# A change to a kernel

A Trainium2 kernel in Tile. Each change is traced through the code before it is run; then its result is given, and at the end why.

## The inputs

From the reference program:

~~~python
D_MODEL = 1024
BATCH = 1
SEQ = 512
DEPTH = 1
HGRN_HEADS = 8
HGRN_DK = 128
HGRN_DV = D_MODEL // HGRN_HEADS
HGRN_KEY_WIDTH = HGRN_HEADS * HGRN_DK
HGRN_WIDTH = HGRN_HEADS * HGRN_DV
HGRN_CHUNK = 64
HYENA_WIDTH = D_MODEL
HYENA_SHORT = 3
HYENA_BANDS = 16
HYENA_EMB = 1 + 2 * HYENA_BANDS
HYENA_FILTER_HIDDEN = 64
HYENA_MIN_DECAY = -math.log(1e-2) / 1.5
HYENA_MAX_DECAY = -math.log(1e-2) / 0.3
PEER_HEADS = 8
PEER_NKEYS = 128
PEER_EXPERTS = PEER_NKEYS * PEER_NKEYS
PEER_QDIM = 256
PEER_TOPK = 16
PEER_TOKEN_BLOCK = 128
N_BRANCHES = 2
IN_SPLITS = (HGRN_KEY_WIDTH, 2 * HGRN_KEY_WIDTH, 3 * HGRN_KEY_WIDTH,
             3 * HGRN_KEY_WIDTH + HGRN_WIDTH, 3 * HGRN_KEY_WIDTH + 2 * HGRN_WIDTH,
             3 * HGRN_KEY_WIDTH + 2 * HGRN_WIDTH + 3 * HYENA_WIDTH)
IN_COLS = 3 * HGRN_KEY_WIDTH + 2 * HGRN_WIDTH + 3 * HYENA_WIDTH + N_BRANCHES * D_MODEL
RMS_EPS = 1e-6
kernel_name = "hgrn2_hyena_peer_hybrid_block"
~~~

The reference program's inputs, by name, type and shape:

~~~text
x: float32 [1, 512, 1024]
norm_mix_g: float32 [1, 1024]
w_in: float32 [1, 1024, 10240]
hgrn_lb_logits: float32 [2, 1024]
hgrn_norm_g: float32 [1, 128]
hyena_conv_w: float32 [1, 3, 3072]
hyena_conv_b: float32 [1, 3072]
filt_w1: float32 [1, 33, 64]
filt_b1: float32 [1, 64]
filt_freq1: float32 [1, 64]
filt_w2: float32 [1, 64, 64]
filt_b2: float32 [1, 64]
filt_freq2: float32 [1, 64]
filt_w3: float32 [1, 64, 2048]
filt_decay: float32 [1, 2048]
hyena_bias: float32 [1, 1024]
w_branch_a: float32 [1, 1024, 1024]
w_branch_b: float32 [1, 1024, 1024]
w_out: float32 [1, 1024, 1024]
norm_ffn_g: float32 [1, 1024]
peer_w_q: float32 [1, 1024, 2048]
peer_subkeys: float32 [1, 8, 2, 128, 128]
peer_u: float32 [1, 16384, 1024]
peer_v: float32 [1, 16384, 1024]
norm_final_g: float32 [1024]
~~~

## The kernel

This version passes the check below.

~~~python
import math
from contextlib import ExitStack
import numpy as np
import concourse.bass as bass
import concourse.tile as tile
from concourse import mybir
F32 = mybir.dt.float32
F32R = mybir.dt.float32r
I32 = mybir.dt.int32
U32 = mybir.dt.uint32
U8 = mybir.dt.uint8
AF = mybir.ActivationFunctionType
ALU = mybir.AluOpType
AX = mybir.AxisListType
PSUM = bass.MemoryType.PSUM
DRAM = bass.MemoryType.DRAM
P = 128
L = 512
D = 1024
KB = D // P
TB = L // P
HEADS = 8
NK = 128
TOPK = 16
EPS = 1e-6
LEVELS = (128, 64, 32, 16, 8, 4, 2)
PAIRS = [(a, b) for a in range(TOPK) for b in range(TOPK) if (a + 1) * (b + 1) <= TOPK]
NPAIR = len(PAIRS)
NEG = -3.0e38
VEC = {}
_o = 0
for _n, _w in (("g_mix", 8), ("lb0", 8), ("lb1", 8), ("hg", 1), ("cw0", 24), ("cw1", 24), ("cw2", 24),
               ("cb", 24), ("hbias", 8), ("f_b1", 1), ("f_q1", 1), ("f_b2", 1), ("f_q2", 1), ("negt", 4),
               ("kscale", 1)):
    VEC[_n] = (_o, _w)
    _o += _w
NVEC = _o
_c2 = (np.array([2 * math.pi - 6.28125], np.float32).view(np.uint32) & np.uint32(0xFFFFF000)).view(np.float32)[0]
TWO_PI = (6.28125, float(_c2), float(2 * math.pi - 6.28125 - float(_c2)))
PI_IN = float(np.float32(3.1415925))
class Ctx:
    pass
def weave(main, fill, per):
    spent = 0.0
    for c in main:
        spent += c or 0.0
        while spent >= per:
            spent -= per
            next(fill, None)
    for _ in fill:
        pass
def mixed(main, fill, n):
    for i, c in enumerate(main):
        yield c
        if i % n == n - 1:
            next(fill, None)
    yield from fill
def run(gen):
    for _ in gen:
        pass
def split(nc, hi, lo, src, eng=None):
    nc.scalar.copy(hi, src)
    return (eng or nc.vector).tensor_sub(lo, src, hi).ins
def mm3(nc, out, terms, stop=True):
    n = len(terms)
    for i, ((ah, al), (bh, bl)) in enumerate(terms):
        nc.tensor.matmul(out, ah, bh, start=(i == 0), stop=False)
        nc.tensor.matmul(out, ah, bl, start=False, stop=False)
        nc.tensor.matmul(out, al, bh, start=False, stop=(stop and i == n - 1))
def vcol(C, name, i=0, n=1):
    o, w = VEC[name]
    return C.vec[:, o + i : o + i + n]
def log_table(C, after=None):
    if after is None:
        return C.nc.scalar.preload_act_table_set("natural_log_exp_and_others").ins
    with C.tc.issue_after(after):
        return C.nc.scalar.preload_act_table_set("natural_log_exp_and_others").ins
def rstd_from(C, out, ms, scale):
    C.nc.scalar.activation(out, ms, AF.Ln, scale=scale, bias=C.eps)
    C.nc.scalar.activation(out, out, AF.Exp, scale=-0.5)
def load_w(C, src, shape, tag="", eng=None):
    nc = C.nc
    raw = C.wraw.tile(shape, F32, name="wraw" + tag)
    nc.sync.dma_start(raw, src)
    hi = C.whi.tile(shape, F32R, name="whi" + tag)
    lo = C.whi.tile(shape, F32R, name="wlo" + tag)
    split(nc, hi, lo, raw, eng)
    return hi, lo
def proj(C, src, xh, xl, eng=None):
    hi, lo = load_w(C, src, [P, KB, P], eng=eng)
    ps = C.ps_mm.tile([P, L], F32, name="ps_mm")
    mm3(C.nc, ps, [((hi[:, k], lo[:, k]), (xh[:, k], xl[:, k])) for k in range(KB)])
    return ps
def block_kernel(tc, a, stop=None):
    nc = tc.nc
    with ExitStack() as ctx:
        const = ctx.enter_context(tc.tile_pool(name="const", bufs=1))
        ident = const.tile([P, P], F32, name="ident")
        ones = const.tile([P, P], F32, name="ones")
        nc.vector.memset(ones, 1.0)
        vec = const.tile([P, NVEC], F32, name="vec")
        nc.scalar.dma_start(vec, a["vec"])
        nc.scalar.dma_start(ident, a["ident"])
        epsc = const.tile([P, 1], F32, name="epsc")
        nc.vector.memset(epsc, EPS)
        C = Ctx()
        C.nc, C.tc, C.a, C.ident, C.ones, C.vec, C.eps, C.stop = nc, tc, a, ident, ones, vec, epsc, stop
        C.outer = ctx
        dp = ctx.enter_context(tc.tile_pool(name="dram", bufs=1, space=DRAM))
        C.Gd = dp.tile([12, P, P * 32], F32, name="Gd")
        C.hd = dp.tile([L, D], F32, name="hd")
        mh, ml = mixer(C)
        with ExitStack() as pctx:
            peer(C, pctx, mh, ml)
def mixer(C):
    nc, tc, a = C.nc, C.tc, C.a
    wctx = C.wctx = ExitStack()
    C.wraw = wctx.enter_context(tc.tile_pool(name="wraw", bufs=3))
    C.whi = wctx.enter_context(tc.tile_pool(name="whi", bufs=2))
    C.ps_mm = wctx.enter_context(tc.tile_pool(name="ps_mm", bufs=3, space=PSUM))
    C.ps_x = wctx.enter_context(tc.tile_pool(name="ps_x", bufs=5, space=PSUM))
    xctx = ExitStack()
    xp = xctx.enter_context(tc.tile_pool(name="xp", bufs=1))
    xh = xp.tile([P, KB, L], F32R, name="xh")
    xl = xp.tile([P, KB, L], F32R, name="xl")
    with tc.tile_pool(name="norm", bufs=1) as np_, tc.tile_pool(name="norm2", bufs=3) as n2:
        xT = np_.tile([P, KB, L], F32, name="xT")
        ss = C.ps_x.tile([P, L], F32, name="ps_x")
        for k in range(KB):
            nc.sync.dma_start(xT[:, k], a["xT"][:, k])
            sq = n2.tile([P, L], F32, name="sq")
            nc.scalar.activation(sq, xT[:, k], AF.Square)
            nc.tensor.matmul(ss, C.ones, sq, start=(k == 0), stop=(k == KB - 1))
        rs = np_.tile([P, L], F32, name="rs")
        rstd_from(C, rs, ss, 1.0 / D)
        for k in range(KB):
            xn = n2.tile([P, L], F32, name="xn")
            nc.vector.scalar_tensor_tensor(xn, xT[:, k], vcol(C, "g_mix", k), rs, op0=ALU.mult, op1=ALU.mult)
            split(nc, xh[:, k], xl[:, k], xn, nc.gpsimd if k % 2 else None)
    rctx = ExitStack()
    branch = rctx.enter_context(tc.tile_pool(name="branch", bufs=1, side="right"))
    C.yb = mg = branch.tile([P, KB, L], F32, name="yb")
    with ExitStack() as c2:
        hyena(C, c2, xh, xl)
    if C.stop == "hyena":
        nc.sync.dma_start(a["dbg"], C.yb)
    with tc.tile_pool(name="gb", bufs=1) as cp, tc.tile_pool(name="gw", bufs=4) as w2:
        yh = cp.tile([P, KB, L], F32R, name="yh")
        yl = cp.tile([P, KB, L], F32R, name="yl")
        gts = []
        for k in range(KB):
            split(nc, yh[:, k], yl[:, k], C.yb[:, k], nc.gpsimd)
        for db in range(KB + 2):
            if db < KB:
                ps = proj(C, a["w_in"][72 + db], xh, xl)
                gt = w2.tile([P, L], F32, name="gt")
                nc.scalar.activation(gt, ps, AF.Sigmoid)
                gts.append(gt)
            if db >= 2:
                ps = proj(C, a["w_b"][db - 2], yh, yl)
                nc.vector.tensor_mul(mg[:, db - 2], ps, gts[db - 2])
    ap = rctx.enter_context(tc.tile_pool(name="branch_a", bufs=1, side="right"))
    ya = ap.tile([P, KB, L], F32, name="ya")
    ga = ap.tile([P, KB, L], F32, name="ga")
    with ExitStack() as c2:
        hgrn(C, c2, xh, xl, ya, ga)
    if C.stop == "hgrn":
        nc.sync.dma_start(a["dbg"], ya)
    xctx.close()
    C.woctx = ExitStack()
    wo = C.wo = C.woctx.enter_context(tc.tile_pool(name="wo", bufs=1))
    mh = wo.tile([P, KB, L], F32R, name="mgh")
    ml = wo.tile([P, KB, L], F32R, name="mgl")
    C.wos = []
    with tc.tile_pool(name="yah", bufs=1) as yp, tc.tile_pool(name="gwa", bufs=2) as w2:
        yh = yp.tile([P, KB, L], F32R, name="yah")
        yl = yp.tile([P, KB, L], F32R, name="yal")
        for k in range(KB):
            split(nc, yh[:, k], yl[:, k], ya[:, k], nc.gpsimd if k % 2 else None)
        nc.scalar.activation(ga, ga, AF.Sigmoid)
        for db in range(KB):
            ps = proj(C, a["w_a"][db], yh, yl)
            t = w2.tile([P, L], F32, name="gt")
            nc.vector.tensor_mul(t, ps, ga[:, db])
            nc.vector.tensor_add(t, t, mg[:, db])
            split(nc, mh[:, db], ml[:, db], t)
            if db >= 2:
                load_wo(C, wo, db - 2)
    rctx.close()
    return mh, ml
def load_wo(C, pool, c):
    nc = C.nc
    if c % 2 == 0:
        C.wos.append((pool.tile([P, KB, 2 * P], F32R, name=f"woh{c}"), pool.tile([P, KB, 2 * P], F32R, name=f"wol{c}")))
    hi, lo = C.wos[c // 2]
    o = (c % 2) * P
    raw = C.wraw.tile([P, KB, P], F32, name="wraw")
    nc.sync.dma_start(raw, C.a["w_o"][c])
    split(nc, hi[:, :, o : o + P], lo[:, :, o : o + P], raw, nc.gpsimd if c % 2 else None)
def reverse(ap):
    step, n = ap.ap[1]
    return bass.AP(ap.tensor, ap.offset + step * (n - 1), [ap.ap[0], [-step, n]])
def hyena(C, ctx, xh, xl):
    nc, tc, a = C.nc, C.tc, C.a
    cp = ctx.enter_context(tc.tile_pool(name="hyc", bufs=1))
    w2 = ctx.enter_context(tc.tile_pool(name="hyw", bufs=2))
    HC = 256
    FH = 64
    NJ = HC // P
    H = L // 2
    def conv(dst, blk):
        ps = proj(C, a["w_in"][40 + blk], xh, xl, nc.gpsimd if blk % 2 else None)
        nc.scalar.activation(dst, ps, AF.Identity, scale=vcol(C, "cw1", blk), bias=vcol(C, "cb", blk))
        nc.vector.scalar_tensor_tensor(dst[:, 1:], ps[:, : L - 1], vcol(C, "cw0", blk), dst[:, 1:], op0=ALU.mult, op1=ALU.add)
        nc.vector.scalar_tensor_tensor(dst[:, : L - 1], ps[:, 1:], vcol(C, "cw2", blk), dst[:, : L - 1], op0=ALU.mult, op1=ALU.add)
    dft = {}
    hid2 = cp.tile([FH, L], F32, name="hid2")
    alt = cp.tile([1, H + 2], F32R, name="alt")
    altc = cp.tile([P, 1], F32R, name="altc")
    def setup(once):
        for name, w in (("ce", H + 2), ("so", H), ("co", H), ("se", H), ("coT", H), ("soT", H + 2)):
            hi = cp.tile([P, 2, w], F32R, name=name + "h")
            lo = cp.tile([P, 2, w], F32R, name=name + "l")
            for t in range(2):
                raw = once.tile([P, L], F32, name="dftraw", tag="ow", bufs=3)[:, :w]
                nc.scalar.dma_start(raw, a[name][:, t])
                split(nc, hi[:, t], lo[:, t], raw)
            dft[name] = (hi, lo)
        raw = once.tile([P, L], F32, name="dftraw", tag="ow", bufs=3)
        nc.scalar.dma_start(raw[:1, : H + 2], a["alt"])
        nc.scalar.dma_start(raw[:, H + 2 : H + 3], a["altc"])
        nc.scalar.copy(alt, raw[:1, : H + 2])
        nc.scalar.copy(altc, raw[:, H + 2 : H + 3])
        zT = w2.tile([P, L], F32, name="zT", tag="x1")[:33]
        nc.scalar.dma_start(zT, a["zT"])
        fw1 = once.tile([33, FH], F32, name="fw1")
        nc.scalar.dma_start(fw1, a["f_w1"])
        fw2 = once.tile([FH, FH], F32, name="fw2")
        nc.scalar.dma_start(fw2, a["f_w2"])
        def sine_layer(dst, ps, b, q):
            arg = once.tile([P, L], F32, name="arg", tag="ow", bufs=3)[:FH]
            kf = once.tile([P, L], F32, name="kf", tag="ow", bufs=3)[:FH]
            nc.vector.tensor_scalar(arg, ps, vcol(C, b)[:FH], vcol(C, q)[:FH], op0=ALU.add, op1=ALU.mult)
            MAGIC = 1.5 * 2.0**23
            nc.vector.tensor_scalar(kf, arg, 1.0 / (2 * math.pi), MAGIC, op0=ALU.mult, op1=ALU.add)
            nc.vector.tensor_scalar(kf, kf, -MAGIC, None, op0=ALU.add)
            for c in TWO_PI:
                nc.vector.scalar_tensor_tensor(arg, kf, -c, arg, op0=ALU.mult, op1=ALU.add)
            nc.vector.tensor_scalar(arg, arg, PI_IN, -PI_IN, op0=ALU.min, op1=ALU.max)
            nc.scalar.activation(dst, arg, AF.Sin)
        hid1 = w2.tile([P, L], F32, name="hid1", tag="vv")[:FH]
        ps = C.ps_x.tile([P, L], F32, name="ps_x")
        nc.tensor.matmul(ps[:FH], fw1, zT, start=True, stop=True)
        sine_layer(hid1, ps[:FH], "f_b1", "f_q1")
        ps = C.ps_x.tile([P, L], F32, name="ps_x")
        nc.tensor.matmul(ps[:FH], fw2, hid1, start=True, stop=True)
        sine_layer(hid2, ps[:FH], "f_b2", "f_q2")
    def ft(dst, mat, fb, src, mid=None):
        mh, ml = dft[mat]
        sl = slice(fb * P, fb * P + P)
        mm3(nc, dst, [((mh[:, t, sl], ml[:, t, sl]), (src[0][:, t], src[1][:, t])) for t in range(2)], stop=mid is None)
        if mid is not None:
            nc.tensor.matmul(dst, alt[:, sl], mid[0], start=False, stop=False)
            nc.tensor.matmul(dst, alt[:, sl], mid[1], start=False, stop=True)
    def nyquist(dst, src, mid):
        for t in range(2):
            nc.tensor.matmul(dst, altc, src[0][:, t], start=(t == 0), stop=False)
            nc.tensor.matmul(dst, altc, src[1][:, t], start=False, stop=False)
        nc.tensor.matmul(dst, alt[:, 0:1], mid[0], start=False, stop=False)
        nc.tensor.matmul(dst, alt[:, 0:1], mid[1], start=False, stop=True)
    def psum(w=HC):
        return C.ps_x.tile([P, L], F32, name="ps_x")[:, :w]
    def hl(pool, shape, name, **kw):
        tag = kw.pop("tag", name)
        return (pool.tile(shape, F32R, name=name + "h", tag=tag + "h", **kw),
                pool.tile(shape, F32R, name=name + "l", tag=tag + "l", **kw))
    for half in range(D // HC):
        x0 = cp.tile([P, NJ, L], F32, name="x0")
        u = cp.tile([P, NJ, L], F32, name="u")
        us = hl(cp, [P, 2, HC], "us")
        ud = hl(cp, [P, 2, HC], "ud")
        um = hl(cp, [1, HC], "um")
        for j in range(NJ):
            cb = half * NJ + j
            x1 = w2.tile([P, L], F32, name="x1")
            vv = w2.tile([P, L], F32, name="vv")
            conv(x1, 8 + cb)
            conv(vv, 16 + cb)
            uj = u[:, j]
            nc.vector.tensor_mul(uj, vv, x1)
            sd = w2.tile([P, 2, H], F32, name="sd")
            rev = reverse(uj[:, H + 1 :])
            nc.scalar.copy(sd[:, :, 0:1], uj[:, None, 0:1].to_broadcast([P, 2, 1]))
            nc.vector.tensor_add(sd[:, 0, 1:], uj[:, 1:H], rev)
            nc.vector.tensor_sub(sd[:, 1, 1:], uj[:, 1:H], rev)
            pt = psum(L)
            for q in range(2):
                for t in range(2):
                    nc.tensor.transpose(pt[:, (2 * q + t) * P : (2 * q + t + 1) * P], sd[:, q, t * P : t * P + P], C.ident)
            js = slice(j * P, j * P + P)
            for q, dst in enumerate((us, ud)):
                split(nc, dst[0][:, :, js], dst[1][:, :, js], pt[:, q * HC : q * HC + HC].rearrange("p (t c) -> p t c", t=2))
            pm = psum(P)
            nc.tensor.matmul(pm[:1], uj[:, H : H + 1], C.ident, start=True, stop=True)
            split(nc, um[0][:, js], um[1][:, js], pm[:1])
            conv(x0[:, j], cb)
        if half == 0:
            with tc.tile_pool(name="hyo", bufs=1, side="right") as once:
                setup(once)
        fw3 = w2.tile([FH, 2, HC], F32, name="fw3", bufs=1)
        nc.scalar.dma_start(fw3, a["f_w3"].rearrange("f (d c) -> f d c", d=2)[:, :, half * HC : half * HC + HC])
        decb = w2.tile([P, 2, HC], F32, name="decb", bufs=1)
        for dr in range(2):
            o = dr * D + half * HC
            nc.scalar.dma_start(decb[:, dr], a["f_decay"][:, o : o + HC].to_broadcast([P, HC]))
        nc.scalar.activation(decb, decb, AF.Abs)
        pm_ = w2.tile([P, 2, 4, HC], F32, name="pm", bufs=1)
        for t in range(TB):
            win = w2.tile([P, 2, HC], F32, name="win")
            nc.scalar.activation(win, decb, AF.Exp, scale=vcol(C, "negt", t))
            ps = psum(2 * HC)
            for dr in range(2):
                nc.tensor.matmul(ps[:, dr * HC : dr * HC + HC], hid2[:, t * P : t * P + P], fw3[:, dr], start=True, stop=True)
            nc.vector.tensor_mul(win, ps.rearrange("p (d c) -> p d c", d=2), win)
            if t == 0:
                nc.vector.memset(win[0:1, 1], 0.0)
            nc.vector.tensor_add(pm_[:, 0, t], win[:, 0], win[:, 1])
            nc.vector.tensor_sub(pm_[:, 1, t], win[:, 0], win[:, 1])
        mid = []
        for q in range(2):
            m = hl(cp, [1, HC], f"fm{q}")
            split(nc, m[0], m[1], pm_[0:1, q, 2])
            mid.append(m)
        nc.vector.memset(pm_[0:1, :, 2], 0.0)
        fold = []
        for q in range(2):
            fh, fl = hl(cp, [P, 4, HC], f"f{q}")
            for o, op in ((0, ALU.add), (2, ALU.subtract)):
                t_ = w2.tile([P, 2, HC], F32, name="fold")
                nc.vector.tensor_tensor(t_, pm_[:, q, 0:2], pm_[:, q, 2:4], op=op)
                split(nc, fh[:, o : o + 2], fl[:, o : o + 2], t_, nc.gpsimd)
                fold.append((fh[:, o : o + 2], fl[:, o : o + 2]))
        ps_, pd_, ms_, md_ = fold
        kA, kB = [], []
        for fb in range(4):
            odd, b = fb // 2, fb % 2
            ps = psum()
            ft(ps, "co" if odd else "ce", b, pd_ if odd else ps_, None if odd else mid[0])
            k_ = cp.tile([P, HC], F32, name=f"kA{fb}")
            if fb == 0:
                nc.scalar.activation(k_, ps, AF.Identity, scale=vcol(C, "kscale"))
            else:
                nc.scalar.mul(k_, ps, 2.0 / 1024)
            kA.append(k_)
            ps = psum()
            ft(ps, "so" if odd else "se", b, ms_ if odd else md_, mid[1] if odd else None)
            k_ = cp.tile([P, HC], F32, name=f"kB{fb}")
            nc.scalar.mul(k_, ps, 2.0 / 1024)
            kB.append(k_)
        kN = w2.tile([1, HC], F32, name="kN", bufs=1)
        ps = psum()
        nyquist(ps[:1], ps_, mid[0])
        nc.scalar.mul(kN, ps[:1], 1.0 / 1024)
        Yr = hl(cp, [P, 4, HC], "Yr", tag="f0")
        Yi = hl(cp, [P, 4, HC], "Yi", tag="f1")
        for fb in range(4):
            odd, b = fb // 2, fb % 2
            ru = psum()
            ft(ru, "co" if odd else "ce", b, ud if odd else us, None if odd else um)
            su = psum()
            ft(su, "so" if odd else "se", b, us if odd else ud, um if odd else None)
            t1 = w2.tile([P, HC], F32, name="t1")
            t2 = w2.tile([P, HC], F32, name="t2")
            nc.vector.tensor_mul(t1, ru, kA[fb])
            nc.vector.tensor_mul(t2, su, kB[fb])
            nc.vector.tensor_sub(t1, t1, t2)
            split(nc, Yr[0][:, fb], Yr[1][:, fb], t1)
            t3 = w2.tile([P, HC], F32, name="t3", tag="t1")
            t4 = w2.tile([P, HC], F32, name="t4", tag="t2")
            nc.vector.tensor_mul(t3, ru, kB[fb])
            nc.vector.tensor_mul(t4, su, kA[fb])
            nc.vector.tensor_add(t3, t3, t4)
            split(nc, Yi[0][:, fb], Yi[1][:, fb], t3)
        un = psum()
        nyquist(un[:1], us, um)
        yn = w2.tile([1, HC], F32, name="yn", bufs=1)
        nc.vector.tensor_mul(yn, un[:1], kN)
        YN = hl(cp, [1, HC], "YN", tag="fm0")
        split(nc, YN[0], YN[1], yn)
        for j in range(NJ):
            cb = half * NJ + j
            cs = slice(j * P, j * P + P)
            pe = psum(H + 2)
            terms = []
            for b in range(2):
                for Y, fb, mat in ((Yr, b, "ce"), (Yi, 2 + b, "soT")):
                    terms.append(((Y[0][:, fb, cs], Y[1][:, fb, cs]), (dft[mat][0][:, b], dft[mat][1][:, b])))
            mm3(nc, pe, terms, stop=False)
            nc.tensor.matmul(pe, YN[0][:, cs], alt, start=False, stop=False)
            nc.tensor.matmul(pe, YN[1][:, cs], alt, start=False, stop=True)
            po = psum(H)
            terms = []
            for b in range(2):
                for Y, fb, mat in ((Yr, 2 + b, "coT"), (Yi, b, "se")):
                    terms.append(((Y[0][:, fb, cs], Y[1][:, fb, cs]), (dft[mat][0][:, b], dft[mat][1][:, b])))
            mm3(nc, po, terms)
            y = w2.tile([P, L], F32, name="yconv")
            ya_ = w2.tile([P, H], F32, name="yodd")
            nc.scalar.copy(ya_, po)
            nc.vector.tensor_add(y[:, :H], pe[:, :H], ya_)
            nc.vector.tensor_sub(reverse(y[:, H + 1 :]), pe[:, 1:H], ya_[:, 1:])
            nc.scalar.copy(y[:, H : H + 1], pe[:, H : H + 1])
            nc.vector.scalar_tensor_tensor(y, u[:, j], vcol(C, "hbias", cb), y, op0=ALU.mult, op1=ALU.add)
            nc.vector.tensor_mul(C.yb[:, cb], y, x0[:, j])
def hgrn(C, ctx, xh, xl, ya, ga):
    nc, tc, a = C.nc, C.tc, C.a
    cp = ctx.enter_context(tc.tile_pool(name="hgc", bufs=1))
    lb = cp.tile([P, HEADS], F32, name="lb")
    omlb = cp.tile([P, HEADS], F32, name="omlb")
    lbs = cp.tile([P, HEADS], F32, name="lbs")
    mx = cp.tile([P, HEADS], F32, name="lbmx")
    e0 = cp.tile([P, 2, HEADS], F32, name="lbe")
    nc.vector.tensor_max(mx, vcol(C, "lb0", 0, 8), vcol(C, "lb1", 0, 8))
    nc.vector.tensor_sub(e0[:, 0], vcol(C, "lb0", 0, 8), mx)
    nc.vector.tensor_sub(e0[:, 1], vcol(C, "lb1", 0, 8), mx)
    nc.scalar.activation(e0, e0, AF.Exp)
    nc.vector.tensor_add(mx, e0[:, 0], e0[:, 1])
    nc.vector.reciprocal(mx, mx)
    nc.vector.tensor_mul(lb, e0[:, 0], mx)
    nc.vector.tensor_scalar(omlb, lb, -1.0, 1.0, op0=ALU.mult, op1=ALU.add)
    nc.vector.tensor_scalar(lbs, lb, 2.0**-60, None, op0=ALU.max)
    masks = cp.tile([P, len(LEVELS), P], U8, name="masks")
    with tc.tile_pool(name="mskf", bufs=1) as mp:
        mf = mp.tile([P, len(LEVELS), P], F32, name="mf")
        nc.scalar.dma_start(mf, a["masks"])
        nc.vector.tensor_copy(masks, mf)
    smask = cp.tile([P, L], F32, name="smask")
    nc.scalar.dma_start(smask, a["smask"])
    w1 = ctx.enter_context(tc.tile_pool(name="hgw1", bufs=1))
    w2 = ctx.enter_context(tc.tile_pool(name="hgw", bufs=2))
    def ap(t, off, dims):
        base = t[:]
        return bass.AP(base.tensor, base.offset + off, [base.ap[0]] + dims)
    st = {}
    def project(hd):
        raw = w2.tile([P, 4, L], F32, name="raw")
        for j, blk in enumerate((8 + hd, 16 + hd, hd, 32 + hd)):
            ps = proj(C, a["w_in"][blk], xh, xl, nc.gpsimd if j % 2 else None)
            nc.scalar.copy(raw[:, j], ps)
            yield
        st[hd] = [raw]
    def values(hd):
        ps = proj(C, a["w_in"][24 + hd], xh, xl, nc.gpsimd)
        vT = w1.tile([P, L], F32, name="vT")
        nc.scalar.copy(vT, ps)
        pt = C.ps_x.tile([P, L], F32, name="ps_x")
        for t in range(TB):
            nc.tensor.transpose(pt[:, t * P : t * P + P], vT[:, t * P : t * P + P], C.ident)
        vh = w2.tile([P, TB, P], F32, name="vh")
        nc.scalar.copy(vh, pt.rearrange("p (t c) -> p t c", t=TB))
        st[hd].insert(1, vh)
    def gates():
        for db in range(KB):
            ps = proj(C, a["w_in"][64 + db], xh, xl, nc.gpsimd if db % 2 else None)
            nc.scalar.copy(ga[:, db], ps)
            yield
    def sigmoids(hd):
        raw = st[hd][0]
        KQ = w2.tile([P, 3, L], F32, name="KQ")
        sg = w1.tile([P, 2, L], F32, name="sg")
        so = w2.tile([P, 2, L], F32, name="so")
        lf = w1.tile([P, 2, L + 1], F32, name="lf")
        nc.scalar.activation(sg, raw[:, 0:2], AF.Sigmoid)
        nc.scalar.activation(KQ[:, 0::2], raw[:, 0:2], AF.Sigmoid, scale=-1.0)
        nc.scalar.activation(so, raw[:, 2:4], AF.Sigmoid)
        nc.vector.memset(lf[:, :, 0:1], 0.0)
        nc.scalar.activation(lf[:, :, 1:], sg, AF.Ln, scale=omlb[:, hd : hd + 1], bias=lbs[:, hd : hd + 1])
        nc.vector.scalar_tensor_tensor(KQ[:, 1], raw[:, 2], omlb[:, hd : hd + 1], so[:, 0], op0=ALU.mult, op1=ALU.mult)
        nc.gpsimd.tensor_mul(so[:, 1], raw[:, 3], so[:, 1])
        st[hd] += [KQ, so, lf]
    def scores(hd):
        raw, vh, KQ, so, lf = st[hd]
        Z = w1.tile([P, 2, L], F32, name="Z")
        nc.vector.tensor_tensor_scan(Z[:, 0], smask, lf[:, 0, 1:], 0.0, op0=ALU.mult, op1=ALU.add)
        nc.vector.tensor_tensor_scan(Z[:, 1], lf[:, 1, :L], smask, 0.0, op0=ALU.add, op1=ALU.mult)
        sct = w2.tile([P, 4, P], F32, name="sct")
        ksum = w1.tile([P, L], F32, name="ksum")
        nc.gpsimd.tensor_add(ksum, KQ[:, 0], KQ[:, 2])
        pd = C.ps_x.tile([P, L], F32, name="ps_x")
        for c in range(4):
            cs = slice(c * P, c * P + P)
            nc.tensor.matmul(pd[:, cs], ksum[:, cs], KQ[:, 1, cs], start=True, stop=True)
        nc.scalar.copy(sct, pd.rearrange("p (c t) -> p c t", c=4))
        yield 2.0
        for li, m in enumerate(LEVELS):
            hm, nb = m // 2, L // m
            Dt = w2.tile([P, 2, L], F32, name="Dt")
            KM = w2.tile([P, 2, L], F32, name="KM")
            h5 = lambda t: t.rearrange("p d (n s i) -> p d n s i", s=2, i=hm)
            ref = ap(Z, hm - 1, [[L + 1, 2], [m, nb], [0, hm]])
            z5, d5, k5 = h5(Z), h5(Dt), h5(KM)
            q5 = KQ.rearrange("p d (n s i) -> p d n s i", s=2, i=hm)
            nc.vector.tensor_tensor(d5[:, :, :, 0], ref, z5[:, :, :, 0], op=ALU.subtract)
            nc.vector.tensor_tensor(d5[:, :, :, 1], z5[:, :, :, 1], ref, op=ALU.subtract)
            nc.scalar.activation(Dt, Dt, AF.Exp)
            nc.vector.tensor_mul(k5[:, :, :, 0], q5[:, 0:2, :, 0], d5[:, :, :, 0])
            nc.vector.tensor_mul(k5[:, 1, :, 1], q5[:, 1, :, 1], d5[:, 0, :, 1])
            nc.vector.tensor_mul(k5[:, 0, :, 1], q5[:, 2, :, 1], d5[:, 1, :, 1])
            pl = C.ps_x.tile([P, L], F32, name="ps_x")
            for c in range(4):
                cs = slice(c * P, c * P + P)
                nc.tensor.matmul(pl[:, cs], KM[:, 0, cs], KM[:, 1, cs], start=True, stop=True)
            nc.vector.copy_predicated(sct, masks[:, li : li + 1, :].to_broadcast([P, 4, P]),
                                      pl.rearrange("p (c t) -> p c t", c=4))
            yield 3.1
        tot = w1.tile([P, 2, 4], F32, name="tot")
        nc.vector.tensor_copy(tot[:, 0], Z[:, 0, P - 1 :: P])
        nc.vector.tensor_add(tot[:, 1], Z[:, 1, P - 1 :: P], lf[:, 1, P::P])
        edec = w1.tile([P, 2, 4], F32, name="edec")
        nc.scalar.activation(edec, tot, AF.Exp)
        EZ = w1.tile([P, 2, L], F32, name="EZ")
        E0 = w1.tile([P, 2, L], F32, name="E0")
        nc.vector.tensor_tensor(EZ.rearrange("p d (c i) -> p d c i", i=P), tot[:, :, :, None].to_broadcast([P, 2, 4, P]),
                                Z.rearrange("p d (c i) -> p d c i", i=P), op=ALU.subtract)
        nc.scalar.activation(EZ, EZ, AF.Exp)
        nc.scalar.activation(E0, Z, AF.Exp)
        nc.vector.tensor_mul(EZ, KQ[:, 0:2], EZ)
        nc.vector.tensor_mul(E0, KQ[:, 1:3], E0)
        yield 3.5
        S = w1.tile([P, 2, 3, P], F32, name="S")
        for dr in range(2):
            src = EZ[:, 0] if dr == 0 else E0[:, 1]
            pt = C.ps_x.tile([P, L], F32, name="ps_x")
            for j in range(3):
                c = j + dr
                nc.tensor.transpose(pt[:, j * P : j * P + P], src[:, c * P : c * P + P], C.ident)
            KT = w1.tile([P, 3, P], F32, name=f"KT{dr}")
            nc.scalar.copy(KT, pt[:, : 3 * P].rearrange("p (j k) -> p j k", j=3))
            pst = C.ps_x.tile([P, L], F32, name="ps_x")
            for j in range(3):
                c = j + dr
                nc.tensor.matmul(pst[:, j * P : j * P + P], KT[:, j], vh[:, c], start=True, stop=True)
            p3 = pst.rearrange("p (j k) -> p j k", k=P)
            order = (0, 1, 2) if dr == 0 else (2, 1, 0)
            prev = None
            for j in order:
                c = j + dr
                if prev is None:
                    nc.vector.tensor_copy(S[:, dr, j], p3[:, j])
                else:
                    nc.vector.scalar_tensor_tensor(S[:, dr, j], S[:, dr, prev], edec[:, dr, c : c + 1], p3[:, j],
                                                   op0=ALU.mult, op1=ALU.add)
                prev = j
            yield 0.7
        st[hd] += [sct, S, EZ, E0]
    def outputs(hd):
        raw, vh, KQ, so, lf, sct, S, EZ, E0 = st[hd]
        po = C.ps_x.tile([P, L], F32, name="ps_x")
        for c in range(4):
            cs = slice(c * P, c * P + P)
            nc.tensor.matmul(po[:, cs], vh[:, c], sct[:, c], start=True, stop=False)
            if c > 0:
                nc.tensor.matmul(po[:, cs], S[:, 0, c - 1], E0[:, 0, cs], start=False, stop=(c == 3))
            if c < 3:
                nc.tensor.matmul(po[:, cs], S[:, 1, c], EZ[:, 1, cs], start=False, stop=True)
        o2 = w1.tile([P, L], F32, name="o2")
        nc.scalar.activation(o2, po, AF.Square)
        pm = C.ps_x.tile([P, L], F32, name="ps_x")
        nc.tensor.matmul(pm, C.ones, o2, start=True, stop=True)
        rs = w1.tile([P, L], F32, name="hrs")
        rstd_from(C, rs, pm, 1.0 / P)
        nc.vector.tensor_mul(rs, po, rs)
        nc.vector.scalar_tensor_tensor(ya[:, hd], rs, vcol(C, "hg"), so[:, 1], op0=ALU.mult, op1=ALU.mult)
    run(project(0))
    sigmoids(0)
    values(0)
    for hd in range(HEADS):
        last = hd == HEADS - 1
        weave(scores(hd), gates() if last else project(hd + 1), 3.5 if last else 6.0)
        if not last:
            sigmoids(hd + 1)
            values(hd + 1)
        outputs(hd)
def token_rstd(C, pool, src, name):
    nc = C.nc
    junk = pool.tile([P, D], F32, name="junk", bufs=1)
    ms = pool.tile([P, 1], F32, name=name)
    nc.scalar.activation(junk, src, AF.Square, accum_out=ms)
    rstd_from(C, ms, ms, 1.0 / D)
    return ms
GTB = 0
DTB = (1, 2, 3)
ND = len(DTB) * P
T0 = DTB[0] * P
RING = 30
GQ = 32
NG = ND // GQ
GR = 8
def peer(C, ctx, mh, ml):
    nc, tc, a = C.nc, C.tc, C.a
    cp = ctx.enter_context(tc.tile_pool(name="prc", bufs=1, side="right"))
    xh = cp.tile([P, KB, L], F32R, name="pxh")
    xl = cp.tile([P, KB, L], F32R, name="pxl")
    xg = cp.tile([P, D], F32, name="xg")
    gate = cp.tile([P, TB, P], F32, name="gate")
    eid = cp.tile([P, TB, P], F32, name="eid")
    v16 = cp.tile([P, TB, 16, TOPK], F32, name="v16")
    i16 = cp.tile([P, TB, 16, TOPK], U32, name="i16")
    pio = cp.tile([P, NPAIR], F32, name="pio")
    nc.gpsimd.iota(pio, pattern=[[1, NPAIR]], base=0, channel_multiplier=0, allow_small_or_imprecise_dtypes=True)
    iota = cp.tile([P, P], F32, name="iota")
    nc.gpsimd.iota(iota, pattern=[[1, P]], base=0, channel_multiplier=0, allow_small_or_imprecise_dtypes=True)
    gidx = cp.tile([P, P], I32, name="gidx")
    gdot = cp.tile([P, P], F32, name="gdot")
    gw = cp.tile([P, P], F32, name="gw")
    queries(C, mh, ml, xh, xl, xg, v16, i16)
    C.wctx.close()
    if C.stop == "mixer":
        return
    rowctx = ExitStack()
    pu = rowctx.enter_context(tc.tile_pool(name="pu", bufs=2))
    ring = rowctx.enter_context(tc.tile_pool(name="ring", bufs=RING + 2))
    ps_a = ctx.enter_context(tc.tile_pool(name="ps_a", bufs=2, space=PSUM))
    acts = {}
    anchor = [None]
    def act_row(r):
        raw = pu.tile([P, KB, P], F32, name="uraw", bufs=3)
        nc.sync.dma_start(raw, a["uT"][r])
        uh = pu.tile([P, KB, P], F32R, name="uh")
        ul = pu.tile([P, KB, P], F32R, name="ul")
        anchor[0] = split(nc, uh, ul, raw, nc.gpsimd)
        pa = ps_a.tile([P, 512], F32, name="ps_a")
        mm3(nc, pa[:, :ND], [((uh[:, k], ul[:, k]), (xh[:, k, T0 : T0 + ND], xl[:, k, T0 : T0 + ND])) for k in range(KB)])
        g = ring.tile([P, ND], F32, name="gact")
        nc.scalar.activation(g, pa[:, :ND], AF.Gelu_apprx_tanh)
        acts[r] = g
    def act_rows(n):
        for r in range(n):
            act_row(r)
            yield
    with tc.tile_pool(name="slw", bufs=2) as sw, tc.tile_pool(name="gb", bufs=1) as gb, \
            tc.tile_pool(name="go", bufs=3) as go, tc.tile_pool(name="ps_g", bufs=3, space=PSUM) as ps_g:
        def main():
            yield from select(C, sw, DTB[0], v16, i16, gate, eid, pio)
            for k, tb in enumerate(DTB):
                nxt = select(C, sw, (DTB + (GTB,))[k + 1], v16, i16, gate, eid, pio)
                yield from mixed(gates_out(C, gb, go, ps_g, k, tb, gate, eid, iota), nxt, 3)
        weave(main(), act_rows(RING), 3.8)
        if C.stop == "select":
            nc.sync.dma_start(a["dbg2"][:, 0], gate)
            nc.sync.dma_start(a["dbg2"][:, 1], eid)
    pv = rowctx.enter_context(tc.tile_pool(name="pv", bufs=2))
    gp = rowctx.enter_context(tc.tile_pool(name="gp", bufs=3))
    ps_o = ctx.enter_context(tc.tile_pool(name="ps_o", bufs=1, space=PSUM))
    acc = [ps_o.tile([P, 2, 512], F32, name=f"acc{t}") for t in range(len(DTB))]
    gacc = xg
    def gather(tab, j):
        t = gp.tile([P, D], F32, name="grow")
        with tc.issue_after(anchor[0]):
            nc.gpsimd.indirect_dma_start(out=t, out_offset=None, in_=tab,
                                         in_offset=bass.IndirectOffsetOnAxis(ap=gidx[:, j : j + 1], axis=0))
        return t
    def gathered():
        nc.vector.tensor_copy(gidx, eid[:, GTB])
        for j in range(P):
            t = gather(a["u"], j)
            nc.vector.scalar_tensor_tensor(t, t, 1.0, xg, op0=ALU.mult, op1=ALU.mult, accum_out=gdot[:, j : j + 1])
            yield 1.2
        nc.scalar.activation(gw, gdot, AF.Gelu_apprx_tanh)
        nc.vector.tensor_mul(gw, gw, gate[:, GTB])
        for j in range(P):
            t = gather(a["v"], j)
            if j == 0:
                nc.vector.tensor_scalar(gacc, t, gw[:, 0:1], None, op0=ALU.mult)
            else:
                nc.vector.scalar_tensor_tensor(gacc, t, gw[:, j : j + 1], gacc, op0=ALU.mult, op1=ALU.add)
            yield 1.2
    prep = {}
    def prepare(r):
        raw = pv.tile([P, D], F32, name="vraw")
        nc.sync.dma_start(raw, a["v"][r * P : r * P + P])
        vh = pv.tile([P, D], F32R, name="vh")
        vl = pv.tile([P, D], F32R, name="vl")
        late = r + RING >= NK
        ins = split(nc, vh, vl, raw, nc.gpsimd if late else None)
        if late:
            anchor[0] = ins
        if r % GR == 0:
            gt = pv.tile([P, NG, GR * GQ], F32, name="gt")
            nc.sync.dma_start(gt, C.Gd[:, :, r * GQ : (r + GR) * GQ].rearrange("g p x -> p g x"))
            prep["gt"] = gt
        o = (r % GR) * GQ
        g = acts.pop(r)
        g3 = g.rearrange("p (g t) -> p g t", t=GQ)
        nc.vector.tensor_mul(g3, g3, prep["gt"][:, :, o : o + GQ])
        gh = pv.tile([P, ND], F32R, name="gh")
        gl = pv.tile([P, ND], F32R, name="gl")
        split(nc, gh, gl, g)
        prep[r] = vh, vl, gh, gl
    def combine(r, ks=range(len(DTB))):
        vh, vl, gh, gl = prep[r]
        for k in ks:
            ts_ = slice(k * P, k * P + P)
            for c in range(2):
                ds_ = slice(c * 512, c * 512 + 512)
                nc.tensor.matmul(acc[k][:, c], gh[:, ts_], vh[:, ds_], start=(r == 0), stop=False)
                nc.tensor.matmul(acc[k][:, c], gh[:, ts_], vl[:, ds_], start=False, stop=False)
                nc.tensor.matmul(acc[k][:, c], gl[:, ts_], vh[:, ds_], start=False, stop=(r == NK - 1))
    def rows():
        prepare(0)
        for r in range(NK):
            if r + RING < NK:
                act_row(r + RING)
            if r + 1 < NK:
                prepare(r + 1)
            if r < NK - 2:
                combine(r)
            elif r == NK - 1:
                for k in range(len(DTB)):
                    for q in (NK - 2, NK - 1):
                        combine(q, (k,))
            yield 7.6 if r + RING < NK else 3.8
    weave(rows(), gathered(), 3.15)
    rowctx.close()
    with tc.tile_pool(name="fin", bufs=1) as fp, tc.tile_pool(name="fin2", bufs=2) as f2:
        gf = fp.tile([P, D], F32, name="gf")
        nc.scalar.dma_start(gf, a["g_fin"].to_broadcast([P, D]))
        for tb in (GTB,) + DTB:
            ht = f2.tile([P, D], F32, name="ht")
            nc.scalar.dma_start(ht, C.hd[tb * P : tb * P + P])
            nc.vector.tensor_add(ht, ht, gacc if tb == GTB else acc[DTB.index(tb)].rearrange("p c d -> p (c d)"))
            rs = token_rstd(C, f2, ht, "frs")
            nc.vector.scalar_tensor_tensor(ht, ht, rs, gf, op0=ALU.mult, op1=ALU.mult)
            nc.sync.dma_start(a["out"][tb * P : tb * P + P], ht)
def queries(C, mh, ml, xh, xl, xg, v16, i16):
    nc, tc, a = C.nc, C.tc, C.a
    with tc.tile_pool(name="wo4", bufs=1) as w4, tc.tile_pool(name="wo2", bufs=2) as wo2:
        load_wo(C, w4, 6)
        load_wo(C, w4, 7)
        gfn = w4.tile([P, D], F32, name="gfn")
        nc.scalar.dma_start(gfn, a["g_ffn"].to_broadcast([P, D]))
        for tb in range(TB):
            h = wo2.tile([P, D], F32, name="h")
            nc.scalar.dma_start(h, a["x"][tb * P : tb * P + P])
            ts_ = slice(tb * P, tb * P + P)
            for c, (hi, lo) in enumerate(C.wos):
                ps = C.ps_mm.tile([P, L], F32, name="ps_mm")
                mm3(nc, ps[:, :256], [((mh[:, k, ts_], ml[:, k, ts_]), (hi[:, k], lo[:, k])) for k in range(KB)])
                nc.vector.tensor_add(h[:, c * 256 : c * 256 + 256], ps[:, :256], h[:, c * 256 : c * 256 + 256])
            nc.scalar.dma_start(C.hd[ts_], h)
            if C.stop == "mixer":
                nc.scalar.dma_start(a["out"][ts_], h)
            rs = token_rstd(C, wo2, h, "prs")
            xn = xg if tb == GTB else h
            nc.vector.scalar_tensor_tensor(xn, h, rs, gfn, op0=ALU.mult, op1=ALU.mult)
            for half in range(2):
                pt = C.ps_x.tile([P, 512], F32, name="ps_x")
                for j in range(4):
                    k = half * 4 + j
                    nc.tensor.transpose(pt[:, j * P : j * P + P], xn[:, k * P : k * P + P], C.ident)
                ks = slice(half * 4, half * 4 + 4)
                split(nc, xh[:, ks, ts_], xl[:, ks, ts_], pt.rearrange("p (j t) -> p j t", j=4))
    C.woctx.close()
    with tc.tile_pool(name="slc", bufs=1) as cp, tc.tile_pool(name="slw0", bufs=2) as w2:
        sk = cp.tile([P, 16, P], F32, name="sk")
        nc.scalar.dma_start(sk, a["skT"])
        def scores(hp, ps):
            qT = w2.tile([P, L], F32, name="qT")
            nc.scalar.copy(qT, ps)
            pt = C.ps_x.tile([P, 512], F32, name="ps_x")
            for tb in range(TB):
                nc.tensor.matmul(pt[:, tb * P : tb * P + P], qT[:, tb * P : tb * P + P], sk[:, hp], start=True, stop=True)
            s = w2.tile([P, TB, P], F32, name="s")
            nc.scalar.copy(s, pt.rearrange("p (t n) -> p t n", t=TB))
            for tb in range(TB):
                top16(C, w2, v16[:, tb, hp], i16[:, tb, hp], s[:, tb])
        first = []
        for hp in range(2):
            hi, lo = load_w(C, a["w_q"][hp], [P, KB, P])
            first.append((hi, lo, C.ps_mm.tile([P, L], F32, name="ps_mm")))
        for half in range(2):
            for hp in range(2):
                hi, lo, ps = first[hp]
                ts_ = slice(half * 256, half * 256 + 256)
                mm3(nc, ps[:, ts_], [((hi[:, k], lo[:, k]), (xh[:, k, ts_], xl[:, k, ts_])) for k in range(KB)])
        for hp in range(16):
            scores(hp, first[hp][2] if hp < 2 else proj(C, a["w_q"][hp], xh, xl, nc.gpsimd if hp % 2 else None))
def pair_groups():
    out, o, aa = [], 0, 0
    while aa < TOPK:
        nb = TOPK // (aa + 1)
        ae = aa
        while ae < TOPK and TOPK // (ae + 1) == nb:
            ae += 1
        out.append((aa, ae - aa, nb, o))
        o += (ae - aa) * nb
        aa = ae
    return out
def select(C, w2, tb, v16, i16, gate, eid, pio):
    nc = C.nc
    i16f = w2.tile([P, 16, TOPK], F32, name="i16f")
    nc.vector.tensor_copy(i16f, i16[:, tb])
    ctop = w2.tile([P, HEADS, TOPK], F32, name="ctop")
    cpos = w2.tile([P, HEADS, TOPK], U32, name="cpos")
    cs = w2.tile([P, HEADS, NPAIR], F32, name="cs")
    ci = w2.tile([P, HEADS, NPAIR], F32, name="ci")
    i1x = w2.tile([P, HEADS, TOPK], F32, name="i1x")
    vv = v16[:, tb].rearrange("p (h q) k -> p h q k", q=2)
    ii = i16f.rearrange("p (h q) k -> p h q k", q=2)
    nc.vector.tensor_scalar(i1x, ii[:, :, 0], 128.0, None, op0=ALU.mult)
    for a0, na, nb, off in pair_groups():
        for dst, x1, x2 in ((cs, vv[:, :, 0], vv[:, :, 1]), (ci, i1x, ii[:, :, 1])):
            nc.vector.tensor_tensor(
                dst[:, :, off : off + na * nb].rearrange("p h (a b) -> p h a b", b=nb),
                x1[:, :, a0 : a0 + na, None].to_broadcast([P, HEADS, na, nb]),
                x2[:, :, None, :nb].to_broadcast([P, HEADS, na, nb]), op=ALU.add)
    yield 2.5
    for hd in range(HEADS):
        top16(C, w2, ctop[:, hd], cpos[:, hd], cs[:, hd])
    yield 5.0
    ex = w2.tile([P, HEADS, TOPK], F32, name="ex")
    sm = w2.tile([P, HEADS], F32, name="sm")
    mx = w2.tile([P, HEADS], F32, name="mx")
    nc.vector.tensor_reduce(mx, ctop, axis=AX.X, op=ALU.max)
    nc.vector.tensor_tensor(ex, ctop, mx[:, :, None].to_broadcast([P, HEADS, TOPK]), op=ALU.subtract)
    nc.scalar.activation(ex, ex, AF.Exp)
    nc.vector.reduce_sum(sm, ex, axis=AX.X)
    nc.vector.reciprocal(sm, sm)
    nc.vector.tensor_tensor(gate[:, tb].rearrange("p (h k) -> p h k", h=HEADS), ex,
                            sm[:, :, None].to_broadcast([P, HEADS, TOPK]), op=ALU.mult)
    cpf = w2.tile([P, HEADS, TOPK], F32, name="cpf")
    nc.vector.tensor_copy(cpf, cpos)
    yield 1.5
    shape = [P, TOPK, NPAIR]
    for hd in range(HEADS):
        one = w2.tile(shape, F32, name="one")
        nc.vector.tensor_tensor(one, pio[:, None, :].to_broadcast(shape), cpf[:, hd, :, None].to_broadcast(shape),
                                op=ALU.is_equal)
        nc.gpsimd.tensor_mul(one, one, ci[:, hd, None, :].to_broadcast(shape))
        nc.vector.reduce_sum(eid[:, tb, hd * TOPK : hd * TOPK + TOPK], one, axis=AX.X)
        yield 1.8
def gates_out(C, gb, go, ps_g, k, tb, gate, eid, iota):
    nc = C.nc
    i1 = gb.tile([P, P], F32, name="i1")
    i2 = gb.tile([P, P], F32, name="i2")
    ii = gb.tile([P, P], I32, name="ii")
    nc.vector.tensor_copy(ii, eid[:, tb])
    nc.vector.tensor_scalar(ii, ii, 127, None, op0=ALU.bitwise_and)
    nc.vector.tensor_copy(i2, ii)
    nc.vector.tensor_sub(i1, eid[:, tb], i2)
    nc.vector.tensor_scalar(i1, i1, 1.0 / 128, None, op0=ALU.mult)
    tr = gb.tile([P, 3, P], F32, name="tr")
    pt = ps_g.tile([P, 512], F32, name="ps_g")
    for j, src in enumerate((i1, i2, gate[:, tb])):
        nc.tensor.transpose(pt[:, j * P : j * P + P], src, C.ident)
    nc.vector.tensor_copy(tr, pt[:, : 3 * P].rearrange("p (j t) -> p j t", j=3))
    NB = P // 4
    made, prods = {}, {}
    for b in range(NB + 2):
        if b < NB:
            t = b * 4
            one = go.tile([P, 2, 4, P], F32, name="one", bufs=3)
            nc.vector.tensor_tensor(one, iota[:, None, None, :].to_broadcast([P, 2, 4, P]),
                                    tr[:, 0:2, t : t + 4, None].to_broadcast([P, 2, 4, P]), op=ALU.is_equal)
            o2 = go.tile([P, 4, P], F32, name="o2", bufs=3)
            for q in range(4):
                nc.scalar.activation(o2[:, q], one[:, 1, q], AF.Copy, scale=tr[:, 2, t + q : t + q + 1])
            made[b] = one, o2
        if 0 < b <= NB:
            one, o2 = made.pop(b - 1)
            pg = prods[b - 1] = ps_g.tile([P, 512], F32, name="ps_g")
            for q in range(4):
                nc.tensor.matmul(pg[:, q * P : q * P + P], o2[:, q], one[:, 0, q], start=True, stop=True)
        if b > 1:
            g, t0 = divmod((b - 2) * 4, GQ)
            if t0 == 0:
                Gs = gb.tile([P, P, GQ], F32, name="Gs", bufs=2)
            nc.scalar.copy(Gs[:, :, t0 : t0 + 4].rearrange("p i t -> p t i"), prods.pop(b - 2).rearrange("p (t i) -> p t i", t=4))
            if t0 + 4 == GQ:
                nc.sync.dma_start(C.Gd[k * (P // GQ) + g], Gs.rearrange("p i t -> p (i t)"))
        yield 1.65
def top16(C, pool, val, idx, src):
    nc = C.nc
    rest = pool.tile(list(src.shape), F32, name="rest", tag=f"rest{src.shape[-1]}")
    nc.vector.max(val[:, 0:8], src)
    nc.vector.max_index(idx[:, 0:8], val[:, 0:8], src)
    nc.vector.match_replace(rest, val[:, 0:8], src, NEG)
    nc.vector.max(val[:, 8:16], rest)
    nc.vector.max_index(idx[:, 8:16], val[:, 8:16], rest)
def constants():
    H = L // 2
    n = np.arange(H)
    def trig(f, k, t):
        return f(2 * np.pi * ((k[None, :] * t[:, None]) % (2 * L)) / (2 * L))
    blk = lambda m: np.ascontiguousarray(m.reshape(2, P, -1).transpose(1, 0, 2), np.float32)
    sign = ((-1.0) ** n)[:, None]
    zero = np.zeros((H, 1))
    c = {"ce": blk(np.concatenate([trig(np.cos, 2 * n, n), sign, zero], 1)), "se": blk(trig(np.sin, 2 * n, n)),
         "co": blk(trig(np.cos, 2 * n + 1, n)), "so": blk(trig(np.sin, 2 * n + 1, n)),
         "coT": blk(trig(np.cos, 2 * n + 1, n).T),
         "soT": blk(np.concatenate([trig(np.sin, 2 * n + 1, n).T, sign, zero], 1)),
         "alt": np.concatenate([sign[:, 0], [1.0, 0.0]])[None].astype(np.float32),
         "altc": sign[:P].astype(np.float32), "ident": np.eye(P, dtype=np.float32)}
    s = np.arange(P)[:, None]
    t = np.arange(P)[None, :]
    masks = np.stack([((s // m) == (t // m)) & ((s % m < m // 2) != (t % m < m // 2)) for m in LEVELS], 1)
    c["masks"] = masks.astype(np.float32)
    sm = np.ones((P, L), np.float32)
    sm[:, ::P] = 0
    c["smask"] = sm
    pos = np.arange(L, dtype=np.float32)
    tt = (pos / np.float32(L - 1)).astype(np.float32)
    bands = np.linspace(1e-4, 15, 16, dtype=np.float32)
    an = (np.float32(2.0 * math.pi / L) * pos[:, None]) * bands[None, :]
    z = np.concatenate([tt[:, None], np.cos(an), -np.sin(an)], -1).astype(np.float32)
    order = np.concatenate([np.arange(H + 1), np.arange(L - 1, H, -1)])
    c["zT"] = np.ascontiguousarray(z[order].T)
    c["_negt"] = np.ascontiguousarray(-tt[order].reshape(TB, P).T)
    ks = np.full((P, 1), 2.0 / 1024, np.float32)
    ks[0] = 1.0 / 1024
    c["_kscale"] = ks
    return c
def layout(inputs):
    A = {k: np.asarray(v) for k, v in inputs.items()}
    c = constants()
    out = {k: v for k, v in c.items() if k[0] != "_"}
    ca = np.ascontiguousarray
    x = A["x"][0]
    out["x"] = ca(x)
    out["xT"] = ca(x.T.reshape(KB, P, L).transpose(1, 0, 2))
    cols = lambda w, width: ca(w.reshape(KB, P, -1, width).transpose(2, 1, 0, 3))
    w = A["w_in"][0]
    out["w_in"] = cols(w, P)
    out["w_v"] = cols(w[:, 3072:4096], 256)
    out["w_a"] = cols(A["w_branch_a"][0], P)
    out["w_b"] = cols(A["w_branch_b"][0], P)
    out["w_o"] = cols(A["w_out"][0], P)
    out["w_q"] = cols(A["peer_w_q"][0], P)
    out["skT"] = ca(A["peer_subkeys"][0].reshape(16, NK, P).transpose(2, 0, 1))
    out["uT"] = ca(A["peer_u"][0].reshape(NK, NK, KB, P).transpose(0, 3, 2, 1))
    out["u"] = ca(A["peer_u"][0])
    out["v"] = ca(A["peer_v"][0])
    out["f_w1"] = ca(A["filt_w1"][0])
    out["f_w2"] = ca(A["filt_w2"][0])
    out["f_w3"] = ca(A["filt_w3"][0])
    out["f_decay"] = ca(A["filt_decay"])
    out["g_ffn"] = ca(A["norm_ffn_g"])
    out["g_fin"] = ca(A["norm_final_g"][None, :])
    vec = np.zeros((P, NVEC), np.float32)
    def put(name, v):
        o, wd = VEC[name]
        v = v.reshape(-1)
        if v.shape[0] == 64:
            vec[:64, o] = v
        else:
            vec[:, o : o + wd] = v.reshape(wd, P).T
    put("g_mix", A["norm_mix_g"][0])
    put("lb0", A["hgrn_lb_logits"][0])
    put("lb1", A["hgrn_lb_logits"][1])
    put("hg", A["hgrn_norm_g"][0])
    for j in range(3):
        put(f"cw{j}", A["hyena_conv_w"][0, j])
    put("cb", A["hyena_conv_b"][0])
    put("hbias", A["hyena_bias"][0])
    put("f_b1", A["filt_b1"][0])
    put("f_q1", A["filt_freq1"][0])
    put("f_b2", A["filt_b2"][0])
    put("f_q2", A["filt_freq2"][0])
    o, wd = VEC["negt"]
    vec[:, o : o + wd] = c["_negt"]
    o, wd = VEC["kscale"]
    vec[:, o : o + wd] = c["_kscale"]
    out["vec"] = vec
    return out
def kernel(**inputs):
    import concourse.bacc as bacc
    from concourse.bass_utils import run_bass_kernel_spmd
    arrays = layout(inputs)
    nc = bacc.Bacc("TRN2", target_bir_lowering=False, num_devices=1)
    args = {k: nc.dram_tensor("in_" + k, v.shape, mybir.dt.from_np(v.dtype), kind="ExternalInput").ap()
            for k, v in arrays.items()}
    args["out"] = nc.dram_tensor("out", (L, D), F32, kind="ExternalOutput").ap()
    with tile.TileContext(nc) as tc:
        block_kernel(tc, args)
    r = run_bass_kernel_spmd(nc, [{"in_" + k: v for k, v in arrays.items()}], core_ids=[0])
    return np.asarray(r.results[0]["out"]).reshape(1, L, D)
~~~

## The check

Each version is built for the chip and then run in the instruction-level simulator with its race detector on. The run must end, and the outputs must be finite and agree with the reference within bounds. A version can fail by a data race, a semaphore race, a deadlock, NaN or inf, wrong values, a read of memory that it has not written, or a refusal by the build. The simulator fills memory that was never written with NaN and refuses most reads of bytes that still belong to an earlier tile. Tile gives a tile its slot at its first write; tiles of one tag take their slots in the order in which the code first writes them, while other ready work may be reordered; a deadlock over slots is found when the kernel is built. The race detector takes semaphore waits and drains, with what follows from them, as order. Queue order serves between TensorE's matmuls and transposes, except in the row-tile case below; on another engine it does not order a compute instruction's write after an earlier compute instruction's read, whatever the distance. It also counts as data races, when nothing orders them, two engines on one PSUM bank and 32-partition quadrant, reads included; two matmuls from different row tiles of one tiling mode into one bank and quadrant; and two Pool instructions in which different Q7 cores both read or both write the same 16 partitions, the cores being counted from each operand's start partition. A wait on an engine's compute instruction covers its earlier compute instructions. Most reads of SBUF or PSUM bytes last written under another tensor's name are refused, padding included.

## Change 1, to the kernel above

~~~diff
--- before.py
+++ after.py
@@ -593,6 +593,7 @@
 ND = len(DTB) * P
 T0 = DTB[0] * P
 RING = 30
+ON_V = 1
 GQ = 32
 NG = ND // GQ
 GR = 8
@@ -645,7 +646,7 @@
             for k, tb in enumerate(DTB):
                 nxt = select(C, sw, (DTB + (GTB,))[k + 1], v16, i16, gate, eid, pio)
                 yield from mixed(gates_out(C, gb, go, ps_g, k, tb, gate, eid, iota), nxt, 3)
-        weave(main(), act_rows(RING), 3.8)
+        weave(main(), act_rows(RING), 3.85)
         if C.stop == "select":
             nc.sync.dma_start(a["dbg2"][:, 0], gate)
             nc.sync.dma_start(a["dbg2"][:, 1], eid)
@@ -849,22 +850,27 @@
     nc.vector.tensor_copy(i2, ii)
     nc.vector.tensor_sub(i1, eid[:, tb], i2)
     nc.vector.tensor_scalar(i1, i1, 1.0 / 128, None, op0=ALU.mult)
-    tr = gb.tile([P, 3, P], F32, name="tr")
+    tr = gb.tile([P, P // 4, 8], F32, name="tr")
+    tg = gb.tile([P, P], F32, name="tg")
     pt = ps_g.tile([P, 512], F32, name="ps_g")
     for j, src in enumerate((i1, i2, gate[:, tb])):
         nc.tensor.transpose(pt[:, j * P : j * P + P], src, C.ident)
-    nc.vector.tensor_copy(tr, pt[:, : 3 * P].rearrange("p (j t) -> p j t", j=3))
+    nc.vector.tensor_copy(tr.rearrange("p b (j t) -> p j b t", j=2), pt[:, : 2 * P].rearrange("p (j b t) -> p j b t", j=2, t=4))
+    nc.vector.tensor_copy(tg, pt[:, 2 * P : 3 * P])
     NB = P // 4
     made, prods = {}, {}
     for b in range(NB + 2):
         if b < NB:
             t = b * 4
-            one = go.tile([P, 2, 4, P], F32, name="one", bufs=3)
-            nc.vector.tensor_tensor(one, iota[:, None, None, :].to_broadcast([P, 2, 4, P]),
-                                    tr[:, 0:2, t : t + 4, None].to_broadcast([P, 2, 4, P]), op=ALU.is_equal)
+            one = go.tile([P, 8, P], F32, name="one", bufs=3)
             o2 = go.tile([P, 4, P], F32, name="o2", bufs=3)
+            nc.vector.tensor_tensor(one[:, :8 - ON_V], iota[:, None, :].to_broadcast([P, 8 - ON_V, P]),
+                                    tr[:, b, : 8 - ON_V, None].to_broadcast([P, 8 - ON_V, P]), op=ALU.is_equal)
             for q in range(4):
-                nc.scalar.activation(o2[:, q], one[:, 1, q], AF.Copy, scale=tr[:, 2, t + q : t + q + 1])
+                if q < 4 - ON_V:
+                    nc.scalar.activation(o2[:, q], one[:, 4 + q], AF.Copy, scale=tg[:, t + q : t + q + 1])
+                else:
+                    nc.vector.tensor_scalar(o2[:, q], iota, tr[:, b, 4 + q : 5 + q], tg[:, t + q : t + q + 1], op0=ALU.is_equal, op1=ALU.mult)
             made[b] = one, o2
         if 0 < b <= NB:
             one, o2 = made.pop(b - 1)
@@ -878,7 +884,7 @@
             nc.scalar.copy(Gs[:, :, t0 : t0 + 4].rearrange("p i t -> p t i"), prods.pop(b - 2).rearrange("p (t i) -> p t i", t=4))
             if t0 + 4 == GQ:
                 nc.sync.dma_start(C.Gd[k * (P // GQ) + g], Gs.rearrange("p i t -> p (i t)"))
-        yield 1.65
+        yield 0.4
 def top16(C, pool, val, idx, src):
     nc = C.nc
     rest = pool.tile(list(src.shape), F32, name="rest", tag=f"rest{src.shape[-1]}")
~~~

### Trace

1. The hunks, in order.
   - Hunk 1 adds the module constant `ON_V = 1`.
   - Hunk 2 raises the weave quota for `act_rows(RING)` from 3.8 to 3.85.
   - Hunk 3, in `gates_out`, makes these changes:
     - `tr` goes from `[P, 3, P]` to `[P, 32, 8]`, and a new tile `tg` `[P, P]` is added in pool `gb`.
     - The single PSUM evacuation of `pt` becomes two copies.
     - `one` goes from `[P, 2, 4, P]` to `[P, 8, P]` under the same tag with three slots. The compare writes seven of its eight rows.
     - Three of the four `o2` rows stay on ScalarE, and row 3 moves to a VectorE `tensor_scalar`.
   - Hunk 4 changes the yielded cost from 1.65 to 0.4.

2. Space. The old `tr` took 3 * 128 * 4 = 1536 bytes per partition. The new one takes 32 * 8 * 4 = 1024, and `tg` takes 512, so the sum is again 1536. `one` is 8 * 128 * 4 = 4096 bytes in both versions. There is no growth.

3. The pacing. Does a smaller yielded cost starve or over-fill `ring`?
   - `select` for `DTB[0]` yields 2.5 + 5.0 + 1.5 + 8 * 1.8 = 23.4.
   - Each `gates_out` now yields 34 * 0.4 = 13.6, so three of them give 40.8.
   - `mixed` discards the value of `next(fill, None)`. Only what is left in `fill` after the main loop is yielded with its cost.
   - A `select` has 3 + 8 = 11 yields. With 34 main steps and `i % 3 == 2`, 11 next calls are made, so at most a bare end remains.
   - The total is 64.2, and 64.2 / 3.85 gives about 16 rows inside the loop.
   - `for _ in fill: pass` then runs the remaining 14 or so.
   - All 30 `act_row` calls still happen before `rows()`, and `ring` has `RING + 2` = 32 slots. Only the trace order moves. This closes.

4. The two evacuations.
   - `tr.rearrange("p b (j t) -> p j b t", j=2)` has shape [128, 2, 32, 4], with element steps 4, 8 and 1.
   - The source `pt[:, : 2 * P].rearrange("p (j b t) -> p j b t", j=2, t=4)` solves b = 256 / 8 = 32, so it has the same shape, with steps 128, 4 and 1.
   - Hence `tr[:, b, 0:4]` holds `i1` for tokens 4b..4b+3 and `tr[:, b, 4:8]` holds `i2`. For b = 31 these are tokens 124..127.
   - `tg` takes `pt[:, 2 * P : 3 * P]`, the transposed gate, which the third transpose wrote (j = 2).
   - Each copy has one PSUM input and an fp32 SBUF output, which VectorE may do.
   - Every byte of `tr` and `tg` is written before use. This closes.

5. The compare. `8 - ON_V` is 7.
   - `one[:, :7]` has shape [128, 7, 128]. The inputs are `iota[:, None, :]` broadcast to [P, 7, P] and `tr[:, b, :7, None]` broadcast to the same shape.
   - Rows 0..3 are the one-hots of `i1` and rows 4..6 those of `i2` for q = 0, 1, 2. Row 7 is never written.
   - Is row 7 read? The ScalarE line reads `one[:, 4 + q]` only for `q < 4 - ON_V`, that is q = 0, 1, 2, so rows 4, 5 and 6. This consumer closes.

6. The new VectorE instruction, for q = 3, is `nc.vector.tensor_scalar(o2[:, q], iota, tr[:, b, 4 + q : 5 + q], tg[:, t + q : t + q + 1], op0=ALU.is_equal, op1=ALU.mult)`.
   - Its scalars are `tr[:, b, 7:8]` and `tg[:, 4b+3 : 4b+4]`, both [P, 1] fp32. The Trainium skill's Vector engine page requires two pointer scalars to share a dtype, and they do.
   - All operands start at partition 0.
   - The value is (iota == i2) * gate, which is what ScalarE's Copy with scale produced from `one`.
   - `o2` rows 0..2 come from ScalarE and row 3 from VectorE, on disjoint bytes, and Tile adds the waits for the matmul that reads them. This closes.

7. The remaining consumer of `one` is the matmul. Was its index adapted to the new shape?
   - Hunk 3 ends at old line 870 (849 + 22 - 1), with `one, o2 = made.pop(b - 1)` as its last context line. Hunk 4 begins at old line 878.
   - The seven lines between, 871..877, are unchanged: `pg = ...`, `for q in range(4):`, the matmul, `if b > 1:`, the `divmod`, `if t0 == 0:` and `Gs = ...`. That count matches, and the new numbering agrees: 850 + 27 = 877, plus 7 gives 884.
   - So the line is still `nc.tensor.matmul(pg[:, q * P : q * P + P], o2[:, q], one[:, 0, q], start=True, stop=True)`.

8. That line at its first use, b = 1, q = 0.
   - Before the change, `one` was [128, 2, 4, 128], so `one[:, 0, q]` was [128, 128], the one-hot of `i1` for token q.
   - Now `one` is [128, 8, 128]. The index 0 selects row 0 and q selects one element of that row. The result is a rank-1 pattern of shape [128]: one fp32 per partition, at column q of token 0's one-hot.
   - The stationary operand `o2[:, 0]` is [128, 128] and the output `pg[:, 0:128]` is [128, 128].
   - `lhsT.T @ rhs`, the product given on the Trainium skill's TensorE page, needs a moving operand with as many columns as the output. Here the moving operand has one column or no free dimension at all, against 128 output columns.
   - The same holds for q = 1, 2, 3 and for every b up to 32, in all three `gates_out` calls.

9. How does that mismatch show?
   - The instruction is built in Python with all shapes known. It runs for every input, since `b = 1` is reached on the first `DTB` block.
   - An output of 128 free elements against a moving operand of one is an inconsistent operand pair, which an operand shape check meets while tracing.
   - The builder's matmul check is not printed. If the pair were accepted, a single product column could fill at most one column of each 128-column range. `nc.scalar.copy(Gs[...], prods.pop(b - 2)...)` would then read `pg` columns that this matmul did not write, or, had the column been repeated, gate values that are wrong. No reading of the line gives the right product.

10. The rest. The Gs copy and its DMA are untouched: `t0` runs 0, 4, ..., 28 and the store fires at `t0 + 4 == 32`. The slot rotation of `one` and `o2` stays three deep with a lag of one step. No further fault appears there.

11. Weighing. The new layout, the seven-row compare and the VectorE row are consistent with each other. The matmul kept the four-dimensional index `one[:, 0, q]` on a tile that now has three dimensions. This fault is certain on every schedule and is met during tracing, before any simulation. The forecast is that the build stops on the mismatched matmul operand. Less likely, a lenient builder lets it through, and an unwritten PSUM read or wrong gates follow.

Verdict before the run: the build refuses it (chance of passing: 2 in 100).

### Result

The version was refused by the build.

~~~text
AssertionError: matmul output free dimension mismatch: expected 1 (rhs free dimension), but got 128
  line 45, in weave: for c in main:
  line 648, in main: yield from mixed(gates_out(C, gb, go, ps_g, k, tb, gate, eid, iota), nxt, 3)
  line 53, in mixed: for i, c in enumerate(main):
  line 879, in gates_out: nc.tensor.matmul(pg[:, q * P : q * P + P], o2[:, q], one[:, 0, q], start=True, stop=True)
~~~

## Trying a fix

Steps 7 and 8 found this fault. The message's rhs free dimension of 1 is `one[:, 0, q]`, one element of row 0 per partition, and its 128 is `pg[:, q * P : q * P + P]`. The repair must pass the 128 columns of row q.

~~~diff
--- before.py
+++ after.py
@@ -877,5 +877,5 @@
             pg = prods[b - 1] = ps_g.tile([P, 512], F32, name="ps_g")
             for q in range(4):
-                nc.tensor.matmul(pg[:, q * P : q * P + P], o2[:, q], one[:, 0, q], start=True, stop=True)
+                nc.tensor.matmul(pg[:, q * P : q * P + P], o2[:, q], one[:, q], start=True, stop=True)
         if b > 1:
             g, t0 = divmod((b - 2) * 4, GQ)
~~~

`one[:, q]` is [128, 128], the one-hot of `i1` for token 4(b - 1)+q, as the old index gave, and rows 0 to 3 are always written by the compare. Space is unchanged, and row 7 stays unread. What remains is risk the build stop had hidden: the two-scalar `tensor_scalar`, the rearranged four-dimensional copy out of PSUM, and a changed trace order from the new pacing. Each traced cleanly, so a pass is likely. Chance of passing: 90 in 100.

The patched version passed the check.

The run confirms that the patched version builds and agrees with the reference within bounds; it was not run on a chip. The patch cures the fault: it restores the `i1` one-hot as the moving operand, adds no order and gives up no part of the change. The matmul was the one index left for the old shape. The new pacing, the split evacuation and the VectorE row passed together, so none of them was tested alone.

## Why change 1 failed

The rule is that, outside FP8 DoubleRow, a matmul's output has as many free elements as its moving operand has columns; it follows from `lhsT.T @ rhs` on the Trainium skill's TensorE page, and the build asserts it. Before the change the four-dimensional tile protected the line: there the index 0 chose the `i1` half and q a whole row of it, so the same text named a full one-hot.

On a chip. The build refuses this version, so no program exists and nothing reaches a chip.

The trace in hindsight. Steps 7 and 8 decided it: the hunk arithmetic shows the matmul line unchanged, and the shape of its operand follows from that. Step 9 left open whether the unprinted builder check would accept the pair; the message settles that it does not. The layout, `tg` and VectorE row of steps 4 to 6 stand unaltered in the patched version, which passed.

To carry over. When a change alters the rank, an axis size or the axis order of a tile, list every later index of that tile, including unchanged lines between hunks, and recompute each operand's shape; here the matmul kept an index made for the old rank.
